# A change to a kernel

A Trainium2 kernel in Tile. Each change is traced through the code before it is run; then its result is given, and at the end why.

## The inputs

From the reference program:

~~~python
D_MODEL = 1024
BATCH = 1
SEQ = 256
DEPTH = 2
DEC_BATCH = 8
DEC_SEQ = 1
PAST_LEN = 256
PAGE_SIZE = 128
HEAD_DIM = 64
MIX_WIDTH = D_MODEL
A_HEADS = (MIX_WIDTH // 2) // HEAD_DIM
A_WIDTH = A_HEADS * HEAD_DIM
B_WIDTH = MIX_WIDTH - A_WIDTH
B_GROUPS = 4
B_GROUP_DIM = B_WIDTH // B_GROUPS
CHUNK = 128
MOBA_BLOCK = 256
MOBA_TOPK = 3
ROPE_THETA = 500000.0
ROPE_DIMS = HEAD_DIM // 4
C_HEADS = (MIX_WIDTH // 2) // HEAD_DIM
C_WIDTH = C_HEADS * HEAD_DIM
D_WIDTH = MIX_WIDTH - C_WIDTH
POOL_WINDOWS = (2, 4, 8, 16)
POOL_GROUPS = len(POOL_WINDOWS)
POOL_GROUP_DIM = D_WIDTH // POOL_GROUPS
POOL_STATE = max(POOL_WINDOWS) - 1
Q_BLOCK = 128
D_FF = ((8 * D_MODEL // 3 + 255) // 256) * 256
CONV_W = 3
EPS = 1e-6
kernel_name = "moba_gmlp_stickbreaking_pool_convffn_step"
~~~

The reference program's inputs, by name, type and shape:

~~~text
x_prompt: float32 [1, 256, 1024]
x_sample: float32 [8, 1, 1024]
cache_l0_kv: float32 [20, 128, 2, 8, 64]
cache_l1_kv: float32 [20, 128, 2, 8, 64]
page_table: int32 [8, 2]
state_l1_pool: float32 [8, 15, 512]
state_ffn_conv: float32 [2, 8, 2, 2816]
l0_norm: float32 [1024]
l0_w_in: float32 [1024, 2560]
l0_sgu_gain: float32 [512]
l0_sgu_w: float32 [4, 128, 128]
l0_sgu_b: float32 [4, 128]
l0_w_out: float32 [1024, 1024]
l1_norm: float32 [1024]
l1_w_in: float32 [1024, 2048]
l1_pool_w: float32 [4, 128, 128]
l1_pool_scale: float32 [512]
l1_w_out: float32 [1024, 1024]
ffn_norm: float32 [2, 1024]
ffn_w_gate: float32 [2, 1024, 2816]
ffn_w_up: float32 [2, 1024, 2816]
ffn_conv_w: float32 [2, 3, 2816]
ffn_conv_b: float32 [2, 2816]
ffn_w_down: float32 [2, 2816, 1024]
final_norm: float32 [1024]
~~~

## The kernel

This version passes the check below. Parts that the changes do not touch are left out, as marked.

~~~python
from contextlib import ExitStack
import numpy as np
import concourse.bass as bass
import concourse.tile as tile
from concourse import mybir
from concourse._compat import with_exitstack
F32 = mybir.dt.float32
F32R = mybir.dt.float32r
BF16 = mybir.dt.bfloat16
I32 = mybir.dt.int32
AF = mybir.ActivationFunctionType
ALU = mybir.AluOpType
AX = mybir.AxisListType
PSUM = bass.MemoryType.PSUM
P = 128
D = 1024
KD = D // P
SEQ = 256
NS = 8
T = SEQ + NS
HD = 64
NH = 8
PAST = 256
PAGE = 128
NPG = PAST // PAGE
NPHYS = 20
SPE = 4
DFF = 2816
NF = DFF // P
EPS = 1e-6
MMB = 4
KQ = 5
WARM = 18
TW = 272
TF = 80
TG = ((0, TF), (TF, T))
YD = ((0, 0, 4, 4), (0, 4, 8, 8), (1, 2, 4, 4), (1, 0, 2, 0), (1, 4, 6, 6), (1, 6, 8, 7))
NEG = -1e30
SCALE = HD ** -0.5
POOLW = (2, 4, 8, 16)
NST = 15
def _split_order(ms, ks, group):
    half = len(ks) // 2
    out = []
    head, rest = ms[:group], ms[group:]
    for part in (ks[:half], ks[half:]):
        for m in head:
            out += [(m, k) for k in part]
    for m in rest:
        out += [(m, k) for k in ks]
    return out
OPEN = (KD - 2) * NF + 14
def _phases():
# ... lines 54 to 63 left out
    ph = []
    for l, ins in enumerate((in0, in1)):
        ph.append((f"in{l}", _split_order(ins, k8, 4) if l else q0 + [(m, k) for m in in0[4:] for k in k8]))
        ph.append((f"out{l}", _split_order(m8, kb, 4)))
        ph.append((f"ff{l}", _split_order(ff, k8, 4)))
        dn = [(m, k) for m in m8 for k in kd[m[1] % 2]]
        if l:
            dn.insert(OPEN, dn.pop((KD - 1) * NF))
        ph.append((f"dn{l}", dn))
    return ph
_PHASES = _phases()
_NB = sum(len(o) for _, o in _PHASES)
AHEAD = _NB - KD * NF + OPEN
C8 = 6
_CHUNKS = [8] * C8 + [16] * ((_NB - 8 * C8) // 16)
assert sum(_CHUNKS) == _NB
_COLS = {"in0": {"q": 0, "k": 4, "v": 8, "bu": 12, "bv": 16}, "in1": {"q": 0, "k": 4, "v": 8, "u": 12}}
def _pack_weights(w_in0, w_out0, w_in1, w_out1, gate, up, down):
    def blocks(w):
        kt, mt = w.shape[0] // P, w.shape[1] // P
        return w.reshape(kt, P, mt, P).transpose(2, 0, 1, 3).reshape(mt * kt, P, P), kt
# ... lines 85 to 88 left out
    for name, w in mats.items():
        b, kts[name] = blocks(w)
        base[name] = n
        parts.append(b)
        n += b.shape[0]
    allb = np.concatenate(parts)
# ... lines 95 to 109 left out
_FIRST = [((0, 2), (0, 1)), ((2, 4), (1, 1)), ((4, 8), (1, 2)), ((8, 12), (2, 3)), ((12, 16), (3, 4)), ((0, 0), (4, 5)), ((0, 0), (5, 8))]
def _first_cols(i):
    (b, e), (m, n) = _FIRST[i]
    return (KD if i == 0 else 0), (e - b) * P, (n - m) * T
def _pack_first(gain, x, chunks):
    w = np.concatenate([c.reshape(P, -1) for c in chunks[:2]], 1)
    rows = []
    for i, ((b, e), (m, n)) in enumerate(_FIRST):
        rows.append(np.concatenate(([gain] if i == 0 else []) + [w[:, b * P:e * P], x[:, m:n].reshape(P, -1)], 1).reshape(-1))
    return np.concatenate(rows)
_VEC = {}
def _vec_layout():
    o = 0
    for n, w in (("n1", 8), ("f0", 8), ("f1", 8), ("fin", 8), ("sg", 4), ("ps", 4),
                 ("cw", 2 * 3 * NF), ("cb", 2 * NF), ("w00", 4), ("b00", 4)):
        _VEC[n] = (o, w)
        o += w
    return o
_NVEC = _vec_layout()
_CST = {}
def _consts():
    f = np.float32
    parts = []
    def add(name, a):
        full = np.zeros((P, a.shape[1]), f)
        full[: a.shape[0]] = a
        _CST[name] = (sum(x.shape[1] for x in parts), a.shape[1])
        parts.append(full)
# ... lines 138 to 142 left out
    C, S = np.ones((P, T), f), np.zeros((P, T), f)
# ... lines 144 to 148 left out
    _EDGE = np.zeros((P, 384), f)
    _EDGE[r[1:], r[1:]], _EDGE[r, 2 * P + r] = 1, 1
    _ROPE = np.ascontiguousarray(np.concatenate([C, S], 1))
# ... lines 152 to 158 left out
    add("icnt", np.concatenate([np.tile((f(1) / np.minimum(np.arange(16) + 1, w).astype(f))[None, :], (P, 1)) for w in POOLW], 1))
    return np.ascontiguousarray(np.concatenate(parts, 1))
_CST_ARR = _consts()
_INS = [
# ... lines 163 to 167 left out
_OUTS = [
# ... lines 169 to 173 left out
def tile_decoder_step(ctx: ExitStack, tc: tile.TileContext, a):
# ... lines 175 to 179 left out
        def keep(i):
            return tc.keep_in_program_order(i) if fixed[0] else i
        def matmul(self, *x, **k):
            return self.keep(nc.tensor.matmul(*x, **k))
        def transpose(self, *x, **k):
            return self.keep(nc.tensor.transpose(*x, **k))
    pe = TensorE()
    con = ctx.enter_context(tc.tile_pool(name="con", bufs=1))
    rawp = ctx.enter_context(tc.tile_pool(name="rawp", bufs=3))
    wsp = ctx.enter_context(tc.tile_pool(name="wsp", bufs=4))
    up = ctx.enter_context(tc.tile_pool(name="up", bufs=27))
    pp = ctx.enter_context(tc.tile_pool(name="pp", bufs=6))
    sm = ctx.enter_context(tc.tile_pool(name="sm", bufs=3))
    drp = ctx.enter_context(tc.tile_pool(name="drp", bufs=1, space=bass.MemoryType.DRAM))
    psm = ctx.enter_context(tc.tile_pool(name="psm", bufs=MMB, space=PSUM))
    psa = ctx.enter_context(tc.tile_pool(name="psa", bufs=8 - MMB, space=PSUM))
    def f4(name, shape=(P, 4, T), dt=F32):
        return up.tile(list(shape), dt, tag="u", name=name)
    def mv(name):
        return [f4(f"{name}_{x}", (P, 4, TW), F32R) for x in "hl"]
    def hl(tiles, k):
        return tiles[k // 4][0][:, k % 4, :T], tiles[k // 4][1][:, k % 4, :T]
    def at(name):
        return psa.tile([P, 512], F32, tag="at", name=name)
    X = con.tile([P, KD, T], F32, name="X")
    VEC = con.tile([P, _NVEC], F32, name="VEC")
    CST = con.tile([P, _CST_ARR.shape[1]], F32, name="CST")
    PT = con.tile([1, NS * NPG], I32, name="PT")
    con.tile([P, 24], F32, name="room")
    CSTATE = con.tile([P, 2, 2, NF, NS], F32, name="CSTATE")
    C0 = con.tile([P, 2, NF, NS], F32, name="C0")
    PALL = con.tile([P, 4, NS, 16], F32, name="PALL")
    def mmb(name):
        return psm.tile([P, 512], F32, tag="mm", name=name)
    def vec(n):
        o, w = _VEC[n]
        return VEC[:, o:o + w]
    def cst(n):
        o, w = _CST[n]
        return CST[:, o:o + w]
# ... lines 220 to 226 left out
    NT = _NB // 8
    raws, splits = {}, {}
    issued = [None]
    def late(dst, src):
        issued[0] = tc.keep_in_program_order(nc.sync.dma_start(dst, src))
    def behind(i, j):
        tc.add_manual_dep(i.ins, j.ins.name, mybir.DependencyInfo(mybir.DependencyClass.NoSync, mybir.DependencyReason.DATA), reason="order")
    def wtiles(tt):
        return [wsp.tile([P, 8 * P], F32R, tag=f"w{x}", name=f"w{x}{tt}") for x in "hl"]
    def raw(ci):
        if ci not in raws:
            n = _CHUNKS[ci] * P
            r = f4(f"raw{ci}", (P, n)) if ci < C8 else rawp.tile([P, n], F32, tag="raw", name=f"raw{ci}")
            o = (coff[ci] - 16) * P * P
            raws[ci] = r
            src = a["w"][o:o + P * n].rearrange("(p f) -> p f", p=P)
            for e in range(0, n, n // 2 if ci == 2 else n):
                d = slice(e, e + (n // 2 if ci == 2 else n))
                late(r[:, d], src[:, d])
        return raws[ci]
    LOOK, ahead = 3, {}
    pos = [0]
    def split(t):
        for tt in range(len(splits), min(t + (2 if t in (3, 20, 21, 108) else LOOK), NT - 1) + 1):
            ci = chunk_of[tt]
            for c in range(ci, min(ci + 3, len(_CHUNKS))):
                raw(c)
            o = (tt * 8 - coff[ci]) * P
            src = raws[ci][:, o:o + 8 * P]
            h, l = splits[tt] = wtiles(tt)
            for i, j in zip((s.activation(h, src, AF.Copy), v.tensor_tensor(l, src, h.bitcast(F32), ALU.subtract)), ahead.pop(tt, ())):
                behind(i, j)
        return splits[t]
# ... lines 260 to 263 left out
    def within(i, j):
        for f in inner.pop((i, j), ()):
            f()
    def run(order, rhs, evac, hooks=None):
        hooks = sorted((hooks or {}).items())
        n = 0
        seen, left, ps = {}, {}, {}
        for m, k in order:
            left[m] = left.get(m, 0) + 1
        for m, k in order:
            i = pos[0]
            pos[0] += 1
            h, l = split(i // 8)
            c = (i % 8) * P
            if m not in ps:
                ps[m] = opened[m] = at(f"mm{i}") if i in spare else psm.tile([P, 512], F32, tag="mm", name=f"mm{i}")
                first = True
            else:
                first = False
            left[m] -= 1
            o = ps[m][:, :T]
            xh, xl = rhs(m, k)
            free = i >= AHEAD and m == ("o", KD - 1)
            pe.matmul(o, h[:, c:c + P], xh, start=first, stop=False, skip_group_check=free)
            if i < 4 * KD:
                four.append((o, h[:, c:c + P], l[:, c:c + P], xh, xl, m if left[m] == 0 else None))
                if len(four) == 4:
                    if i == 3:
                        turns = ((2, 0), (2, 1), (4, 0), (4, 1), (4, 2), (4, 3), (2, 2), (2, 3))
                    else:
                        turns = [(x, f) for x in ((4, 2) if i // 4 in (KQ - 1, KQ + 1, KQ + 2) else (2, 4)) for f in range(4)]
                    for j, (x, f) in enumerate(turns):
                        b, wh, wl, xh, xl, d = four[f]
                        pe.matmul(b, wl if x == 2 else wh, xh if x == 2 else xl, start=False, stop=d is not None and j > 3)
                    for b, _, _, _, _, d in four:
                        if d is not None:
                            evac(d, b)
                    four.clear()
            else:
                within(i, 0)
                pe.matmul(o, h[:, c:c + P], xl, start=False, stop=False, skip_group_check=free)
                within(i, 1)
                pe.matmul(o, l[:, c:c + P], xh, start=False, stop=left[m] == 0, skip_group_check=free)
                if left[m] == 0:
                    evac(m, o)
            n += 1
            while hooks and n >= round(8 * (hooks[0][0] + 1)):
                for f in hooks.pop(0)[1]:
                    f()
    orders = dict(_PHASES)
    regs = []
    def page_regs(n):
        i = len(regs)
        loads, vals = nc.values_load_multi_w_load_instructions(PT[0:1, i:i + n], [mybir.EngineType.SP], min_val=0, max_val=NPHYS - 1)
        for x in loads:
            behind(x, issued[0])
        regs.extend(vals)
    CS = f4("ropecs", (P, 2, T))
# ... lines 322 to 345 left out
    GAIN = first[0][0]
# ... lines 347 to 353 left out
    ones = con.tile([P, P], F32, name="ones")
    v.memset(ones, 1.0)
    onesr = con.tile([P, P], F32R, name="onesr")
    g.tensor_copy(onesr, ones)
    epst = con.tile([P, 1], F32, name="epst")
    v.memset(epst, EPS)
    def operand_tile(dst, m, src, gain, pin=False):
        h, l = dst[0][:, m % 4, :T], dst[1][:, m % 4, :T]
        i = s.activation(h, src, AF.Copy, scale=gain)
        j = v.scalar_tensor_tensor(l, src, gain, h.bitcast(F32), ALU.mult, ALU.subtract)
        if pin:
            tc.keep_in_program_order(i)
            tc.keep_in_program_order(j)
    class Norm:
        def __init__(self, name, two=False):
            self.name, self.two, self.last = name, two, []
            self.acc = None
            self.seeded = False
        def seed(self, x):
            self.acc, self.seeded = x, True
        def add(self, m, src=None):
            q = sm.tile([P, T], F32, tag="sq", name=f"sq_{self.name}{m}")
# ... lines 376 to 382 left out
            elif m == (0 if self.seeded else 1):
                n = sm.tile([P, T], F32, tag="acc", name=f"acc_{self.name}", bufs=2)
# ... lines 385 to 388 left out
        def finish(self, pin=False, cut=False, inv=False):
            if not cut:
                return rstd_of([self.acc] + self.last, 1.0 / D, self.name, pin, eps=not self.seeded)
            return rstd_of(cut_sum(self.acc, self.name), 1.0 / D, self.name, pin, w=onesr, inv=inv)
    cast = [None]
    def cut_sum(x, name, e=g, pin=False):
        if name in ("f0", "n1", "f1"):
            h, l = [pp.tile([P, 384], F32R, tag="p", name=f"acc{c}_{name}")[:, o:o + T] for c, o in (("h", 24), ("l", 16))]
        else:
            h, l = [sm.tile([P, T], F32R, tag="rz", name=f"acc{c}_{name}", bufs=4) for c in "hl"]
        cast[0] = s.activation(h, x, AF.Copy)
        if pin:
            tc.keep_in_program_order(cast[0])
            return [h, l], lambda: tc.keep_in_program_order(v.tensor_tensor(l, x, h.bitcast(F32), ALU.subtract))
        e.tensor_tensor(l, x, h.bitcast(F32), ALU.subtract)
        return [h, l]
    def rstd_of(parts, scale, name, pin=False, bank=None, w=None, inv=False, eps=True):
        p = (bank or at)(f"ns_{name}")
        for i, x in enumerate(parts):
            mm = pe.matmul(p[:, :T], ones if w is None else w, x, start=i == 0, stop=i == len(parts) - 1)
            if pin:
                tc.keep_in_program_order(mm)
        R = sm.tile([P, T], F32, tag="R", name=f"R_{name}", bufs=2)
        if inv:
            L = sm.tile([P, T], F32, tag="rinv", name=f"L_{name}", bufs=1)
# ... lines 414 to 418 left out
    def rstd_from(p, scale, name, eps=True, R=None):
        if R is None:
            R = sm.tile([P, T], F32, tag="R", name=f"R_{name}", bufs=2)
        s.activation(R, p[:, :T], AF.Ln, bias=epst if eps else 0.0, scale=scale)
        last[0] = s.activation(R, R, AF.Exp, scale=-0.5)
        return R
    last, held_by = [None], [None]
    def halves(h, l, src, pin=False):
        i = s.activation(h, src, AF.Copy)
        if pin:
            tc.keep_in_program_order(i)
        held_by[0] = v.tensor_tensor(l, src, h.bitcast(F32), ALU.subtract)
    def page_list(cache, name, turned=None):
        tiles, todo = [], []
        def load(i):
            if i % NPG == 0:
                tiles.append(f4(f"{name}_{i}", (P, NPG, 512)))
            src = cache if turned is None or i < NPG * SPE else turned
            late(tiles[i // NPG][:, i % NPG, :], src[bass.ds(regs[i], 1), :, :].rearrange("o p f -> (o p) f"))
        return tiles, [lambda i=i: load(i) for i in range(NS * NPG)]
    def drip_of(todo, n):
        def f():
            for _ in range(min(n, len(todo))):
                todo.pop(0)()
        return f
    def sample_z(name):
        qz = f4(f"qz_{name}", (P, 4, NS, 32))
        g.memset(qz, 0.0)
        return qz
    def sample_q(qz, q4, copy):
        flat = qz.rearrange("p t s c -> p t (s c)")
        for c in range(2):
            b = 64 * c
            copy(flat[b:b + 64, :, c::34], q4[b:b + 64, :, SEQ:T])
        return qz
    def sample_score(ps, qz, kt, seqs):
        for sq in seqs:
            for t in range(4):
                pe.matmul(ps[32 * t:32 * t + 32, :PAST].rearrange("p (g k) -> p g k", g=NPG), qz[:, t, sq, :],
                          kt[sq][:, :, t * P:(t + 1) * P], start=sq == 0, stop=sq == NS - 1, skip_group_check=True)
    def to_pz(src, fn):
        for pg in range(NPG):
            x = src[:, pg * P:(pg + 1) * P].rearrange("p (t x) -> p t x", x=32)[:, :, :2 * NS].rearrange("p t (s c) -> p t s c", c=2)
            s.activation(PZ[:, pg, :, 0:NH].rearrange("p s (t c) -> p t s c", c=2), x[:, :, :SPE], fn)
    def sample_av(st, pz, vtiles, name):
        pv = at(f"pv_{name}")
        for pg in range(NPG):
            for sq in range(SPE):
                pe.matmul(pv[32 * sq:32 * sq + 32, :], pz[:, pg, sq, :], vtiles[sq][:, pg, :],
                          start=pg == 0, stop=pg == NPG - 1, skip_group_check=True)
        s.activation(st["msk"], pv, AF.Copy)
    def sample_out(msk, name):
        out = []
        ps = [at(f"po_{name}{r}") for r in range(2)]
        for t in range(4):
            for r, po in enumerate(ps):
                o, a0 = (HF - 2) * t, r * HF
                pe.transpose(po[:, o:o + HF], msk[a0:a0 + HF, t * P:(t + 1) * P], ident[a0:a0 + HF, a0:a0 + HF])
        for r, po in enumerate(ps):
            for c in range(2):
                out.append((64 * c, r, po[64 * c:64 * c + 64, c:c + 4 * HF:NH].rearrange("p (t s g) -> p t s g", t=4, s=2)[:, :, :, 0:2]))
        return out
    def of_half(x, r):
        return x.rearrange("p t (g r s) -> p t r s g", g=2, r=2)[:, :, r]
    def spread_of(name, st, pr, vtiles):
        zd = drp.tile([2 * (NS - SPE), 4, PAST], F32, name=f"zd_{name}")
        spread = {}
        def store():
            for t in range(4):
                late(zd[:, t], st[pr][32 * t + 2 * SPE:32 * t + 2 * NS, :PAST])
            st["osam"] = sm.tile([P, 4, NS], F32, tag="osam", name=f"osam_{name}", bufs=1)
        def load(i):
            pb = spread[i] = f4(f"pb{i}_{name}", (P, 4, PAST))
            for c in range(2):
                late(pb[64 * c:64 * c + 64], zd[2 * i + c].unsqueeze(0).to_broadcast([64, 4, PAST]))
        def value(n, then=None):
            i, t = n // 4, n % 4
            x = spread[i][:, t, :].rearrange("p (g k) -> p g k", g=NPG)
            j = v.tensor_tensor_reduce(out=x, in0=x, in1=vtiles[SPE + i][:, :, t * P:(t + 1) * P], scale=1.0, scalar=0.0,
                                       op0=ALU.mult, op1=ALU.add, accum_out=st["osam"][:, t, SPE + i:SPE + i + 1])
            tc.keep_in_program_order(j)
            if n == 15 and then is not None:
                ahead[then] = cast[0], j
        return store, load, value
    PZ = con.tile([P, NPG, SPE, 32], F32, name="PZ")
    g.memset(PZ, 0.0)
    qz0 = sample_z("l0")
    HF = P // 2
    def turn(blocks, name, bank=None):
        ps = [(bank or at)(f"{name}_{r}") for r in range(2)]
        for i, x in enumerate(blocks):
            for r, p in enumerate(ps):
                a0 = r * HF
                pe.transpose(p[:, i * HF:(i + 1) * HF], x[a0:a0 + HF, :], ident[a0:a0 + HF, a0:a0 + HF])
        return ps
    def v_turn(vt, src, ts, name, bank=None, e=None):
        n = len(ts)
        ps = turn([src[:, t, kb * P:(kb + 1) * P] for kb in range(2) for t in ts], f"vtp_{name}{ts[0]}", bank)
        for r, p in enumerate(ps):
            d, x = vt.rearrange("p b (t r d) -> p b t r d", r=2, d=HF)[:, :, ts[0]:ts[0] + n, r, :], p[:, :2 * n * HF].rearrange("p (b t d) -> p b t d", b=2, t=n)
            if (e[r] if isinstance(e, tuple) else e) is v:
                held_by[0] = v.tensor_copy(d, x)
            else:
                s.activation(d, x, AF.Copy)
    def p_turn(dst, ws, name, pin=False, e=None, after=None, bank=None):
        ps = turn([w[:, i * P:(i + 1) * P] for w in ws for i in range(3)], name, bank)
        for r, p in enumerate(ps):
            d, x = dst.rearrange("p h (i r d) -> p (h i) r d", r=2, d=HF)[:, :, r, :], p[:, :6 * HF].rearrange("p (x d) -> p x d", d=HF)
            i = v.tensor_copy(d, x) if e is v else s.activation(d, x, AF.Copy)
            held_by[0] = i
            if pin:
                tc.keep_in_program_order(i)
            if after is not None:
                behind(i, after)
    def av(pav, vt, w, h):
        o = pav[64 * (h % 2):64 * (h % 2) + 64, :SEQ]
        pe.matmul(o, vt[:, 0, h * HD:(h + 1) * HD], w[:, :SEQ], start=True, stop=False)
        pe.matmul(o[:, P:], vt[:, 1, h * HD:(h + 1) * HD], w[:, SEQ:], start=False, stop=True)
    def gelu_set():
        tc.keep_in_program_order(s.preload_act_table_set("gelu_apprx_tanh_and_others"))
    def sigmoid_set():
        tc.keep_in_program_order(s.preload_act_table_set("sigmoid_and_others"))
    def lnexp():
        tc.keep_in_program_order(s.preload_act_table_set("natural_log_exp_and_others"))
    class Hooks(dict):
        def at(self, n, f, *args):
            self.setdefault(n, []).append(lambda: f(*args))
    def conv_prep(l):
        cw = vec("cw")
        w = lambda i: cw[:, (l * 3 + i) * NF:(l * 3 + i + 1) * NF].unsqueeze(2).to_broadcast([P, NF, NS])
        t = sm.tile([P, NF, NS], F32, tag="cprep", name=f"cprep{l}", bufs=1)
        g.tensor_tensor(C0[:, l], CSTATE[:, l, 0], w(0), ALU.mult)
        g.tensor_tensor(t, CSTATE[:, l, 1], w(1), ALU.mult)
        g.tensor_tensor(C0[:, l], C0[:, l], t, ALU.add)
        nc.sync.dma_start(a[f"cs{l}"], CSTATE[:, l, 1])
    def ffn(l, xg, R, down_evac, hooks=None):
        cw, cb = vec("cw"), vec("cb")
        wc = lambda i, j: cw[:, (l * 3 + i) * NF + j:(l * 3 + i) * NF + j + 1]
        cvo = sm.tile([P, NF, 10], F32, tag="cvo", name=f"cvo{l}", bufs=1)
        act = [mv(f"a{l}_{i}") for i in range((NF + 3) // 4)]
        half = {}
        def evac(m, o):
            n, j = m
            if n == "g":
                wk = f4(f"wk{l}_{j}", (P, 2, T))
                C = wk[:, 0, :]
                G = wk[:, 1, :]
# ... lines 566 to 575 left out
            else:
                wk = half.pop(j)
                C, A = wk[:, 0, :], wk[:, 1, :]
# ... lines 579 to 586 left out
    def residual(gain, name, operand=True, R=None, plain=False):
        xg = [mv(f"xg_{name}{i}") for i in range(2)] if operand else None
        nrm = Norm(name, not operand)
        def evac(m, o):
            m = m[1]
            if R is not None and not plain:
                z = sm.tile([P, T], F32, tag="rz", name=f"z_{name}{m}", bufs=4)
# ... lines 594 to 605 left out
    def pick(xg):
        return lambda m, k: hl(xg, k)
    def sub(ph, names):
        return [(m, k) for m, k in orders[ph] if m[0] in names]
# ... lines 610 to 612 left out
    def square(m):
        tc.keep_in_program_order(s.activation(sqw[m // 4][:, m % 4, :], xin[m], AF.Square))
    for tt in range(2):
        splits[tt] = wtiles(tt)
    def part(i, eng):
        (b, e), _ = _FIRST[i]
        h, l = [w[:, (b % 8) * P:(b % 8) * P + (e - b) * P] for w in splits[b // 8]]
        src = first[i][1]
        tc.keep_in_program_order(s.activation(h, src, AF.Copy) if eng is s else v.tensor_copy(h, src))
        return lambda: tc.keep_in_program_order(v.tensor_tensor(l, src, h.bitcast(F32), ALU.subtract))
    def whole(tt, cut=(0, 8)):
        if tt not in splits:
            splits[tt] = wtiles(tt)
        c = slice(cut[0] * P, cut[1] * P)
        h, l = [x[:, c] for x in splits[tt]]
        ci = chunk_of[tt]
        o = (tt * 8 - coff[ci]) * P
        src = raws[ci][:, o + c.start:o + c.stop]
        tc.keep_in_program_order(s.activation(h, src, AF.Copy))
        tc.keep_in_program_order(v.tensor_tensor(l, src, h.bitcast(F32), ALU.subtract))
    def operand(m):
        operand_tile(xg[m // 4], m, xin[m], GAIN[:, m:m + 1], pin=True)
# ... lines 635 to 653 left out
    add = lambda o, x, y: tc.keep_in_program_order(v.tensor_tensor(o, x, y, ALU.add))
# ... lines 655 to 662 left out
    R0, held = [], []
    def norm0():
        p = at("ns_n0")
        def one(i):
            tc.keep_in_program_order(pe.matmul(p[:, :T], onesr, x0[i], start=i == 0, stop=i == 1))
        blk(38, one, 0)
        blk(40, one, 1)
        blk(40, lambda: root0(p))
    def root0(p):
        R = rstd_from(p, 1.0 / D, "n0")
        R0.append(R)
        for m, o in held[:4]:
            tc.keep_in_program_order(in0_evac(m, o))
        for i in range(2):
            j = tc.keep_in_program_order(v.tensor_tensor(rope[:, i, :], CS[:, i, :], R, ALU.mult))
        ahead[8] = last[0], j
        for m, o in held[4:]:
            in0_evac(m, o)
    maskb0 = con.tile([P, 384], BF16, name="maskb0")
    g.memset(maskb0[:, P:SEQ], 0.0)
    def masks():
        for b in (0, SEQ):
            tc.keep_in_program_order(s.activation(maskb0[:, b:b + P], cst("m0"), AF.Copy))
# ... lines 686 to 688 left out
    def in0_evac(m, o):
# ... lines 690 to 693 left out
        if n in "qk":
            d = (q4 if n == "q" else k4)[:, t, :]
            z = sm.tile([P, T], F32, tag="rz", name=f"rz_{n}{t}", bufs=4)
# ... lines 697 to 709 left out
    vtiles, vload = page_list(a["vp0"], "V0", a["vt0"])
    st0 = {}
    vt = f4("vt0", (P, 2, 512))
    catA, catB = mv("catA0"), mv("catB0")
    def heads(t):
        return [(q4[b:b + 64, t, :], k4[b:b + 64, t, :]) for b in (0, 64)]
    def s_qk(t):
        pss, hd = [(mmb if t == 2 else at)(f"S0_{2 * t + i}") for i in range(2)], heads(t)
        for ps, (qh, kh) in zip(pss, hd):
            tc.keep_in_program_order(pe.matmul(ps[:, 0:P], qh[:, 0:P], kh[:, 0:P], start=True, stop=False, skip_group_check=True))
        for ps, (qh, kh) in zip(pss, hd):
            tc.keep_in_program_order(pe.matmul(ps[:, P:384], qh[:, P:SEQ], kh[:, 0:SEQ], start=False, stop=True, skip_group_check=True))
        if t == 3:
            for u in range(2):
                s_tr(u)
        for i, ps in enumerate(pss):
            s_soft(2 * t + i, ps)
    def s_soft(h, ps):
        st = sm.tile([P, 4], F32, tag="st", name=f"st0_{h}")
        pr = pp.tile([P, 384], F32, tag="p", name=f"p0_{h}")
        for i, c in enumerate((slice(0, P), slice(P, 384))):
            v.tensor_tensor_reduce(out=pr[:, c], in0=ps[:, c], in1=maskb0[:, c], scale=-1.0, scalar=-NEG, op0=ALU.add, op1=ALU.min, accum_out=st[:, i:i + 1])
        for i, c in enumerate((slice(0, P), slice(P, 384))):
            e = s.activation(pr[:, c], pr[:, c], AF.Exp, bias=st[:, i:i + 1], scale=-1.0, accum_out=st[:, 2 + i:3 + i])
            st0["exp", h, i] = e
# ... lines 735 to 737 left out
        v.tensor_scalar(pr[:, 0:P], pr[:, 0:P], st[:, 2:3], None, ALU.mult)
        s.activation(pr[:, P:384], pr[:, P:384], AF.Copy, scale=st[:, 3:4])
        st0["p", h] = pr
    def s_tr(t):
        pT = st0["pT", t] = f4(f"pT0_{t}", (P, 2, 384))
        p_turn(pT, [st0.pop(("p", 2 * t + i)) for i in range(2)], f"pt0_{t}", e=v if t > 1 else s, after=cast[0] if t < 2 else None, bank=mmb if t == 1 else None)
    def s_av(t):
        w = st0.pop(("pT", t))
        pav = at(f"pav0_{t}")
        for hh in range(2):
            av(pav, vt, w[:, hh, :], 2 * t + hh)
        halves(catA[0][:, t, :SEQ], catA[1][:, t, :SEQ], pav[:, :SEQ])
    L1 = PAST + 1
    def sm_soft():
        own = sm.tile([P, 4, 32], F32, tag="own", name="own", bufs=1)
# ... lines 753 to 757 left out
        for t in range(4):
            pe.matmul(pS[32 * t:32 * t + 32, PAST:L1], own[:, t, :], ones[:, 0:1], start=True, stop=True, skip_group_check=True)
        st = sm.tile([P, 2], F32, tag="sts", name="sts", bufs=1)
        ahead[19] = st0["mu"], v.tensor_reduce(st[:, 0:1], pS[:, :L1], AX.X, ALU.max, negate=True)
        pr = pp.tile([P, L1], F32, tag="p", name="psamp")
        s.activation(pr, pS[:, :L1], AF.Exp, bias=st[:, 0:1], accum_out=st[:, 1:2])
        v.reciprocal(st[:, 1:2], st[:, 1:2])
        v.tensor_scalar(pr, pr, st[:, 1:2], None, ALU.mult)
        ow = sm.tile([P, 4 * NS], F32, tag="ow", name="ow", bufs=1)
        v.tensor_scalar(ow, cst("sm"), pr[:, PAST:L1], None, ALU.mult)
        st0["ps"], st0["ow"] = pr, ow
    def sm_tr():
        pr = st0["ps"]
        pP = mmb("pP")
        for pg in range(NPG):
            pe.transpose(pP[:, pg * P:(pg + 1) * P], pr[:, pg * P:(pg + 1) * P], ident)
        to_pz(pP, AF.Copy)
        pO = mmb("pO")
        pe.matmul(pO[:, :4 * NS], cst("hs"), st0["ow"], start=True, stop=True)
        ob = sm.tile([P, 4, NS], F32, tag="ob", name="ob", bufs=1)
        s.activation(ob, pO[:, :4 * NS].rearrange("p (t s) -> p t s", s=NS), AF.Copy)
        st0["ob"] = ob
        st0["msk"] = f4("msk0", (P, 512))
    def sm_out():
        ob = st0["ob"]
        v.tensor_tensor(ob, ob, v4[:, :, SEQ:T], ALU.mult)
        for b, r, po in sample_out(st0["msk"], "l0"):
            s.activation(of_half(st0["osam"][b:b + 64], r)[..., 0:1], po[..., 0:1], AF.Copy)
    def sm_cut():
        osam = st0["osam"]
        v.tensor_tensor(osam, osam, st0["ob"], ALU.add)
        halves(catA[0][:, :, SEQ:T], catA[1][:, :, SEQ:T], osam)
    sguc = f4("sguc", (P, 2, 4, P))
    def sgu_load():
        late(sguc[:, 0], a["sguw"].rearrange("p (g t) -> p g t", t=P))
        late(sguc[:, 1], a["sgub"].rearrange("p (g t) -> p g t", t=P))
    def sgu_mask():
        tril = sm.tile([P, P], F32, tag="tril", name="tril", bufs=1)
        tc.keep_in_program_order(v.tensor_scalar(tril, cst("m0"), 0.0, None, ALU.is_lt))
        v.tensor_tensor(tril, tril, ident, ALU.add)
        g.tensor_tensor(sguc[:, 0], sguc[:, 0], tril.unsqueeze(1).to_broadcast([P, 4, P]), ALU.mult)
    def sum4(e, t4, name):
        acc = sm.tile([P, T], F32, tag="acc", name=name, bufs=2)
        tc.keep_in_program_order(e.tensor_tensor(acc, t4[:, 0, :], t4[:, 1, :], ALU.add))
        e.tensor_tensor(acc, acc, t4[:, 2, :], ALU.add)
        st0["sum"] = e.tensor_tensor(acc, acc, t4[:, 3, :], ALU.add)
        return acc
    SUM1, SUM2 = v, v
    def gm_first():
        gelu_set()
        tc.keep_in_program_order(s.activation(bv4, bv4, AF.Gelu_apprx_tanh))
        lnexp()
    def gm_mean():
        st0["acc"] = cut_sum(sum4(SUM1, bv4, "bsum"), "bsum")
    def gm_var():
        pmu = mmb("pmu")
        for i, x in enumerate(st0["acc"]):
            pe.matmul(pmu[:, :T], onesr, x, start=i == 0, stop=i == 1)
        mu = sm.tile([P, T], F32, tag="sq", name="mu")
        i = s.activation(mu, pmu[:, :T], AF.Copy, scale=1.0 / 512)
        st0["mu"] = i
        behind(st0["exp", 5, 0], i)
# ... lines 820 to 824 left out
    def gm_norm():
        Rb = rstd_of(st0["acc"], 1.0 / 512, "sgu", bank=mmb, w=onesr)
        for t in range(4):
            v.scalar_tensor_tensor(bv4[:, t, :], bv4[:, t, :], vec("sg")[:, t:t + 1], Rb, ALU.mult, ALU.mult)
        bvn = sm.tile([P, 4, NS], F32, tag="bvn", name="bvn", bufs=1)
        g.tensor_copy(bvn, bv4[:, :, SEQ:T])
        st0["bvn"] = bvn
        st0["vgt"] = f4("vgt", (P, 2, 512))
    def gm_tr():
        v_turn(st0["vgt"], bv4, range(4), "sgu", mmb, v)
    def gm_own():
        wide = lambda n: vec(n).unsqueeze(2).to_broadcast([P, 4, NS])
        bs = bv4[:, :, SEQ:T]
        g.tensor_tensor(bs, bs, wide("w00"), ALU.mult)
        g.tensor_tensor(bs, bs, wide("b00"), ALU.add)
    def gm_gate(t):
        pf = (at if t == 3 else mmb)(f"pf{t}")
        for c in range(2):
            pe.matmul(pf[:, c * P:(c + 1) * P], st0["vgt"][:, c, t * P:(t + 1) * P], sguc[:, 0, t, :], start=True, stop=True)
        v.tensor_tensor(bv4[:, t, :SEQ].rearrange("p (c t) -> p c t", c=2), pf[:, :SEQ].rearrange("p (c t) -> p c t", c=2),
                        sguc[:, 1, t, :].unsqueeze(1).to_broadcast([P, 2, P]), ALU.add)
        v.tensor_tensor(bu4[:, t, :], bu4[:, t, :], bv4[:, t, :], ALU.mult)
        halves(catB[0][:, t, :T], catB[1][:, t, :T], bu4[:, t, :])
    def gm_gelu():
        i = s.preload_act_table_set("gelu_apprx_tanh_and_others")
        tc.keep_in_program_order(i)
        behind(i, last[0])
        tc.keep_in_program_order(s.activation(bu4, bu4, AF.Gelu_apprx_tanh))
    hk = Hooks()
    fixed[0] = True
    blk = lambda b, f, *x: hk.at(b / 8 - 1, f, *x)
    def sm_q():
        st0["qz"] = sample_q(qz0, q4, lambda o, i: s.activation(o, i, AF.Copy))
    def sm_score():
        st0["sc"] = mmb("sc0")
        sample_score(st0["sc"], st0["qz"], ktiles, range(NS))
    def hold(tt):
        ahead[tt] = cast[0], held_by[0]
    def late_x(m):
        late(X[:, m, :], a["x"].rearrange("p (m t) -> p m t", t=T)[:, m, :])
# ... lines 865 to 889 left out
    blk(144, hold, 21)
    blk(152, gm_own)
    for t in range(4):
        blk(152, gm_gate, t)
    blk(152, hold, 22)
    blk(159, lambda: sample_av(st0, PZ, vtiles, "l0"))
    blk(156, lambda: late(a["bvn"], st0["bvn"]))
    sm_store, sm_load, sm_value = spread_of("l0", st0, "ps", vtiles)
    blk(134, sm_store)
    for i, b in enumerate((136.0, 136.0, 138.0, 138.0)):
        blk(b, sm_load, i)
    for i in range(16):
        blk(160, sm_value, i)
    run(orders["in0"], pick(xg), in0_evac, hk)
    nc.sync.dma_start(a["v0"], v4)
    hk = Hooks()
    blk(4, sm_out)
    blk(4, lambda: v_turn(vt, v4, range(4), "v0", e=s))
    blk(4, sm_cut)
    blk(4, hold, 23)
    blk(15, hold, 24)
    for t in range(4):
        blk(9, s_av, t)
    blk(24, lnexp)
    blk(20, lambda: late(CSTATE, a["cstate"].rearrange("p (l i j s) -> p l i j s", l=2, i=2, j=NF)))
    for l in range(2):
        blk(40, conv_prep, l)
    xg, nrm, evac = residual(vec("f0"), "f0")
    run(orders["out0"], pick([catA, catB]), evac, hk)
    fixed[0] = False
    R = nrm.finish(cut=True)
    gelu_set()
    xg1, nrm1, evac = residual(vec("n1"), "n1", R=R)
    ktiles, kload = page_list(a["kt1"], "K1")
    vtiles, vload = page_list(a["vp1"], "V1", a["vt1"])
    hk = Hooks()
    for n in range(8):
        hk.at(n, drip_of(kload, 2))
    ffn(0, xg, R, evac, hk)
    late(PALL, a["pstate"].rearrange("p (g s i) -> p g s i", g=4, s=NS))
# ... lines 930 to 935 left out
    plp = sm.tile([P, 4, NST], F32, tag="plp", name="plp", bufs=1)
    icnt = cst("icnt").rearrange("p (g i) -> p g i", g=4)
    st1 = {}
    qz1 = sample_z("l1")
    early = []
    def norm1():
        x = cut_sum(nrm1.acc, "n1")
        p = at("ns_n1")
        R1.append(None)
        def one(i):
            pe.matmul(p[:, :T], onesr, x[i], start=i == 0, stop=i == 1)
        def last_one():
            nonlocal R
            one(1)
            R = rstd_from(p, 1.0 / D, "n1")
            sigmoid_set()
            R1[0] = R
            for m, o in early:
                in1_evac(m, o)
# ... lines 955 to 959 left out
    keeps = [con.tile([P, 385], F32, name=f"keep{i}") for i in range(2)]
# ... lines 961 to 963 left out
    def stick(w, z, t):
        n, keep = 384, keeps[t % 2]
        for a0, a1 in ((1, P), (P + 1, n)):
            s.activation(keep[:, a0:a1], z[:, a0:a1], AF.Sigmoid, scale=-1.0)
        s.activation(w, z, AF.Sigmoid)
        v.tensor_tensor_scan(keep[:, 1:n][:, ::-1], keep[:, 1:n][:, ::-1], edge[:, 1:][:, ::-1], 0.0, ALU.mult, ALU.max)
        v.tensor_tensor(w, w, keep[:, 1:], ALU.mult)
    def stick_all(w, z):
        n = PAST
        keep = pp.tile([P, n], F32, tag="p", name="keep_s")
        s.activation(keep, z, AF.Sigmoid, scale=-1.0)
        s.activation(w, z, AF.Sigmoid)
        v.tensor_tensor_scan(keep[:, ::-1], keep[:, ::-1], edge[:, P:P + 1].to_broadcast([P, n]), 1.0, ALU.mult, ALU.max)
        v.tensor_tensor(w[:, :n - 1], w[:, :n - 1], keep[:, 1:], ALU.mult)
    def z_qk(t):
        pss = [at(f"Z1_{2 * t + i}") for i in range(2)]
        hd = [(q4[b:b + 64, t, :], k4[b:b + 64, t, :]) for b in (0, 64)]
        for ps, (qh, kh) in zip(pss, hd):
            pe.matmul(ps[:, 0:P], qh[:, 0:P], kh[:, 0:P], start=True, stop=False, skip_group_check=True)
        for ps, (qh, kh) in zip(pss, hd):
            pe.matmul(ps[:, P:384], qh[:, P:SEQ], kh[:, 0:SEQ], start=False, stop=True, skip_group_check=True)
        for i, ps in enumerate(pss):
            w = st1["w", 2 * t + i] = pp.tile([P, 384], F32, tag="p", name=f"w1_{2 * t + i}")
            stick(w, ps[:, :384], 2 * t + i)
        if t == 3:
            lnexp()
    def z_tr(t, pin=False):
        pT = st1["pT", t] = f4(f"pT1_{t}", (P, 2, 384))
        p_turn(pT, [st1.pop(("w", 2 * t + hh)) for hh in range(2)], f"pt1_{t}", pin)
    def z_av(t):
        pav, pT = at(f"pav1_{t}"), st1.pop(("pT", t))
        for hh in range(2):
            av(pav, vt, pT[:, hh, :], 2 * t + hh)
        halves(catA[0][:, t, :SEQ], catA[1][:, t, :SEQ], pav[:, :SEQ])
    def zs_q():
        st1["qz"] = sample_q(qz1, q4, v.tensor_copy)
    def zs_score():
        ps = at("sc1")
        sample_score(ps, st1["qz"], ktiles, range(NS))
        w = st1["zs"] = pp.tile([P, PAST], F32, tag="p", name="zs")
        stick_all(w, ps[:, :PAST])
    def zs_tr():
        pP = mmb("pP1")
        for pg in range(NPG):
            pe.transpose(pP[:, pg * P:(pg + 1) * P], st1["zs"][:, pg * P:(pg + 1) * P], ident)
        to_pz(pP, AF.Copy)
        st1["msk"] = f4("msk1", (P, 512))
    def zs_out():
        osam = st1["osam"]
        for b, r, po in sample_out(st1["msk"], "l1"):
            v.tensor_copy(of_half(osam[b:b + 64], r)[..., 0:1], po[..., 0:1])
        halves(catA[0][:, :, SEQ:T], catA[1][:, :, SEQ:T], osam, True)
    PW = 16
    U, A, B = [f4(f"pool{x}", (P, 4, PW + SEQ)) for x in "uab"]
    for z in (U, A, B):
        g.memset(z[:, :, 0:PW], 0.0)
    pl = f4("pl")
    def pool_in(t, o):
        v.tensor_tensor(U[:, t, PW:], o[:, :SEQ], R[:, :SEQ], ALU.mult)
        v.tensor_tensor(PALL[:, t, :, NST], o[:, SEQ:T], R[:, SEQ:T], ALU.mult)
    def pool_sum():
        g.tensor_copy(plp, U[:, :, PW + SEQ - NST:])
        src = U
        for t, W in enumerate(POOLW):
# ... lines 1028 to 1031 left out
            hd = sm.tile([P, 16], F32, tag="hd", name=f"hd{t}", bufs=2)
            v.tensor_tensor(hd[:, :W], src[:, t, PW:PW + W], icnt[:, t, :W], ALU.mult)
            v.tensor_tensor(pl[:, t, :W], hd[:, :W], U[:, t, PW:PW + W], ALU.subtract)
            ss = sm.tile([P, NS], F32, tag="ss", name=f"ss{t}", bufs=2)
            v.tensor_reduce(ss, PALL[:, t, :, 16 - W:16], AX.X, ALU.add)
            v.scalar_tensor_tensor(pl[:, t, SEQ:T], ss, 1.0 / W, PALL[:, t, :, NST], ALU.mult, ALU.subtract)
    def pool_cut():
        st1["pw"] = f4("pwr", (P, 2, 4, P), F32R)
        st1["pl"] = mv("plr")
        for src, h, l in ((pw, st1["pw"][:, 0], st1["pw"][:, 1]), (pl, *(i[:, :, :T] for i in st1["pl"]))):
            s.activation(h, src, AF.Copy)
            v.tensor_tensor(l, src, h.bitcast(F32), ALU.subtract)
    def pool_mix(t):
        pm = mmb(f"pm{t}")
        w = [st1["pw"][:, i, t, :] for i in range(2)]
        x = [i[:, t, :T] for i in st1["pl"]]
        for i, j in ((0, 0), (0, 1), (1, 0)):
            pe.matmul(pm[:, :T], w[i], x[j], start=i + j == 0, stop=i == 1)
        hh, ll = catB[0][:, t, :T], catB[1][:, t, :T]
        gs = vec("ps")[:, t:t + 1]
        s.activation(hh, pm[:, :T], AF.Copy, scale=gs)
        i = v.scalar_tensor_tensor(ll, pm[:, :T], gs, hh.bitcast(F32), ALU.mult, ALU.subtract)
        if t == 3:
            ahead[111] = cast[0], i
    def in1_evac(m, o):
        n, t = m
        if R1 == [None]:
            early.append((m, o))
            return
        if n == "q":
            v.scalar_tensor_tensor(q4[:, t, :], o, SCALE, R, ALU.mult, ALU.mult)
        elif n == "u":
            pool_in(t, o)
        else:
            v.tensor_tensor((k4 if n == "k" else v4)[:, t, :], o, R, ALU.mult)
    hk = Hooks()
    fixed[0] = True
    blk = lambda b, f, *x: hk.at(b / 8 - 1, f, *x)
    blk(19, norm1)
    blk(33, pool_sum)
    for n in range(8):
        blk(40 + 8 * n, drip_of(vload, 2))
    blk(72, zs_q)
    blk(80, z_qk, 0)
    blk(80, zs_score)
    blk(93, zs_tr)
    zs_store, zs_load, zs_value = spread_of("l1", st1, "zs", vtiles)
    blk(90, zs_store)
    for i, b in enumerate((98.0, 100.0, 102.0, 106.0)):
        blk(b, zs_load, i)
    for i, b in enumerate((107.0, 107.0, 110.0, 112.0, 112.0, 112.0, 112.0, 114.0, 116.0, 120.0, 120.0, 127.9, 127.9, 127.9, 127.9, 127.9)):
        blk(b, zs_value, i, 113)
    blk(93, z_qk, 1)
    blk(93, z_tr, 0)
    blk(105, z_tr, 1, True)
    blk(105, z_qk, 2)
    blk(105, lambda: sample_av(st1, PZ, vtiles, "l1"))
    blk(117, z_qk, 3)
    blk(117, z_tr, 2)
    blk(84, late, a["poolp"], plp)
    blk(84, late, a["pools"], PALL)
    blk(112, late, a["k1"], k4)
    blk(74, pool_cut)
    for i, b in enumerate((109, 111, 113, 115)):
        blk(b, pool_mix, i)
    blk(117, lambda: v_turn(vt, v4, range(0, 2), "v1", mmb))
    run(orders["in1"], pick(xg), in1_evac, hk)
    hk = Hooks()
    blk(6, z_tr, 3, True)
    blk(6, lambda: v_turn(vt, v4, range(2, 4), "v1", mmb))
    blk(6, zs_out)
# ... lines 1103 to 1108 left out
    R, RI = nrm.finish(cut=True, inv=True)
    gelu_set()
    _, nrm, evac = residual(vec("fin"), "fin", operand=False, R=R, plain=True)
    def over_r(m):
        if m == 0:
            E = sm.tile([P, T], F32, tag="rz", name="eps_r", bufs=4)
            s.activation(E, RI, AF.Square, scale=(EPS * D / P) ** 0.5)
            nrm.seed(E)
        tc.keep_in_program_order(v.tensor_tensor(X[:, m, :], X[:, m, :], RI, ALU.mult))
    def add_x():
        o = opened["o", KD - 1][:, :T]
        tc.keep_in_program_order(v.tensor_tensor(o, o, X[:, KD - 1, :], ALU.add))
    hk = Hooks()
    for m in range(KD):
        hk.at(((m - (m == KD - 1)) * NF + 8) / 8 - 1, over_r, m)
    hk.at((OPEN + 1) / 8 - 1, add_x)
    HV = [slice(*c) for c in TG]
    fin4 = f4("fin4", (P, 2, T))
    keep = tc.keep_in_program_order
    def end(o):
        for c in HV:
            keep(s.activation(fin4[:, 0, c], o[:, c], AF.Square))
        keep(v.tensor_scalar(X[:, KD - 1, :], o, vec("fin")[:, KD - 1:KD], None, ALU.mult))
    ffn(1, xg, R, evac, hk)
    ns = [at(f"ns_end{i}") for i in range(2)]
    for i, c in enumerate(HV):
        keep(pe.matmul(ns[i][:, c], ones, nrm.acc[:, c], start=True, stop=False))
    for i, c in enumerate(HV):
        keep(pe.matmul(ns[i][:, c], ones, fin4[:, 0, c], start=False, stop=True))
    r = fin4[:, 1, :]
    for i, c in enumerate(HV):
        keep(s.activation(fin4[:, 0, c], ns[i][:, c], AF.Ln, bias=0.0, scale=1.0 / D))
        if i:
# ... lines 1142 to 1145 left out
    Y = []
    for i, (h, m, e, x) in enumerate(YD):
        n = TG[h][1] - TG[h][0]
        y = f4(f"yo{i}", (P, e - m, n))
        for q, b, c, w in ((v, m, x, ns[h]), (g, x, e, r)):
            if b < c:
                keep(q.tensor_tensor(y[:, b - m:c - m], X[:, b:c, HV[h]], w[:, HV[h]].unsqueeze(1).to_broadcast([P, c - b, n]), ALU.mult))
        Y.append(y)
    for i, (h, m, e, x) in enumerate(YD):
        keep((s if x < e else nc.sync).dma_start(out[h][:, m:e, :], Y[i]))
def _lay(inp):
# ... lines 1157 to 1160 left out
    vecs = {"n1": col(f["l1_norm"]), "f0": col(f["ffn_norm"][0]), "f1": col(f["ffn_norm"][1]),
            "fin": col(f["final_norm"]), "sg": col(f["l0_sgu_gain"]), "ps": col(f["l1_pool_scale"]),
            "cw": col(f["ffn_conv_w"].reshape(-1)), "cb": col(f["ffn_conv_b"].reshape(-1)),
            "w00": np.tile(f["l0_sgu_w"][:, 0, 0][None, :], (P, 1)), "b00": np.tile(f["l0_sgu_b"][:, 0][None, :], (P, 1))}
    ws = _pack_weights(f["l0_w_in"], f["l0_w_out"], f["l1_w_in"], f["l1_w_out"], f["ffn_w_gate"], f["ffn_w_up"], f["ffn_w_down"])
    xt = x.T.reshape(KD, P, T).transpose(1, 0, 2)
    return {
# ... lines 1168 to 1180 left out
        "sgub": np.tile(f["l0_sgu_b"].reshape(1, 512), (P, 1)),
        "poolw": f["l1_pool_w"].transpose(1, 0, 2).reshape(P, 512),
    }
def kernel(**inputs):
# ... lines 1185 to 1189 left out
    for n, arr in lay.items():
        arr = np.ascontiguousarray(arr)
        arrays["in_" + n] = arr
        aps[n] = nc.dram_tensor("in_" + n, arr.shape, mybir.dt.from_np(arr.dtype), kind="ExternalInput").ap()
    for n, shape in _OUTS:
        aps[n] = nc.dram_tensor("out_" + n, shape, F32, kind="ExternalOutput").ap()
# ... lines 1196 to 1201 left out
    def kv(k, w):
        st = np.stack([o[k].transpose(2, 1, 0).reshape(T, NH, HD), o[w].transpose(2, 1, 0).reshape(T, NH, HD)], 1)
        return st[None, :SEQ], st[SEQ:, None]
# ... lines 1205 to 1218 left out
~~~

## The check

Each version is built for the chip and then run in the instruction-level simulator with its race detector on. The run must end, and the outputs must be finite and agree with the reference within bounds. A version can fail by a data race, a semaphore race, a deadlock, NaN or inf, wrong values, a read of memory that it has not written, or a refusal by the build. The simulator fills memory that was never written with NaN and refuses most reads of bytes that still belong to an earlier tile. Tile gives a tile its slot at its first write; tiles of one tag take their slots in the order in which the code first writes them, while other ready work may be reordered; a deadlock over slots is found when the kernel is built.

## Change 1, to the kernel above

~~~diff
--- before.py
+++ after.py
@@ -24,7 +24,7 @@
 PAGE = 128
 NPG = PAST // PAGE
 NPHYS = 20
-SPE = 4
+SPE = 2
 DFF = 2816
 NF = DFF // P
 EPS = 1e-6
@@ -464,22 +464,21 @@
         pv = at(f"pv_{name}")
         for pg in range(NPG):
             for sq in range(SPE):
-                pe.matmul(pv[32 * sq:32 * sq + 32, :], pz[:, pg, sq, :], vtiles[sq][:, pg, :],
-                          start=pg == 0, stop=pg == NPG - 1, skip_group_check=True)
+                j = 32 * (NPG * sq + pg)
+                pe.matmul(pv[j:j + 32, :], pz[:, pg, sq, :], vtiles[sq][:, pg, :], start=True, stop=True, skip_group_check=True)
         s.activation(st["msk"], pv, AF.Copy)
     def sample_out(msk, name):
-        out = []
-        ps = [at(f"po_{name}{r}") for r in range(2)]
+        part = sm.tile([P, 4, SPE, NPG], F32, tag="part", name=f"part_{name}", bufs=1)
+        ps = [at(f"po_{name}{r}") for r in range(SPE)]
         for t in range(4):
             for r, po in enumerate(ps):
                 o, a0 = (HF - 2) * t, r * HF
                 pe.transpose(po[:, o:o + HF], msk[a0:a0 + HF, t * P:(t + 1) * P], ident[a0:a0 + HF, a0:a0 + HF])
         for r, po in enumerate(ps):
             for c in range(2):
-                out.append((64 * c, r, po[64 * c:64 * c + 64, c:c + 4 * HF:NH].rearrange("p (t s g) -> p t s g", t=4, s=2)[:, :, :, 0:2]))
-        return out
-    def of_half(x, r):
-        return x.rearrange("p t (g r s) -> p t r s g", g=2, r=2)[:, :, r]
+                b = 64 * c
+                s.activation(part[b:b + 64, :, r, :], po[b:b + 64, c:c + 4 * HF:NH].rearrange("p (t s g) -> p t s g", t=4, s=2)[..., 0], AF.Copy)
+        return part
     def spread_of(name, st, pr, vtiles):
         zd = drp.tile([2 * (NS - SPE), 4, PAST], F32, name=f"zd_{name}")
         spread = {}
@@ -497,7 +496,7 @@
             j = v.tensor_tensor_reduce(out=x, in0=x, in1=vtiles[SPE + i][:, :, t * P:(t + 1) * P], scale=1.0, scalar=0.0,
                                        op0=ALU.mult, op1=ALU.add, accum_out=st["osam"][:, t, SPE + i:SPE + i + 1])
             tc.keep_in_program_order(j)
-            if n == 15 and then is not None:
+            if n == 4 * (NS - SPE) - 1 and then is not None:
                 ahead[then] = cast[0], j
         return store, load, value
     PZ = con.tile([P, NPG, SPE, 32], F32, name="PZ")
@@ -781,8 +780,8 @@
     def sm_out():
         ob = st0["ob"]
         v.tensor_tensor(ob, ob, v4[:, :, SEQ:T], ALU.mult)
-        for b, r, po in sample_out(st0["msk"], "l0"):
-            s.activation(of_half(st0["osam"][b:b + 64], r)[..., 0:1], po[..., 0:1], AF.Copy)
+        part = sample_out(st0["msk"], "l0")
+        v.tensor_tensor(st0["osam"][:, :, :SPE], part[..., 0], part[..., 1], ALU.add)
     def sm_cut():
         osam = st0["osam"]
         v.tensor_tensor(osam, osam, st0["ob"], ALU.add)
@@ -896,10 +895,12 @@
     blk(156, lambda: late(a["bvn"], st0["bvn"]))
     sm_store, sm_load, sm_value = spread_of("l0", st0, "ps", vtiles)
     blk(134, sm_store)
-    for i, b in enumerate((136.0, 136.0, 138.0, 138.0)):
+    for i, b in enumerate((136.0,136.0,136.0,136.0,153.0,153.0)):
         blk(b, sm_load, i)
-    for i in range(16):
-        blk(160, sm_value, i)
+    late_values = (158,158,158,158,160,160,160,160,160,160,160,160,160,160,160,160,160,160,160,160,160,160,160,160)
+    for i, b in enumerate(late_values):
+        if b <= 160:
+            blk(b, sm_value, i)
     run(orders["in0"], pick(xg), in0_evac, hk)
     nc.sync.dma_start(a["v0"], v4)
     hk = Hooks()
@@ -907,6 +908,9 @@
     blk(4, lambda: v_turn(vt, v4, range(4), "v0", e=s))
     blk(4, sm_cut)
     blk(4, hold, 23)
+    for i, b in enumerate(late_values):
+        if b > 160:
+            blk(b - 160, sm_value, i)
     blk(15, hold, 24)
     for t in range(4):
         blk(9, s_av, t)
@@ -1010,8 +1014,8 @@
         st1["msk"] = f4("msk1", (P, 512))
     def zs_out():
         osam = st1["osam"]
-        for b, r, po in sample_out(st1["msk"], "l1"):
-            v.tensor_copy(of_half(osam[b:b + 64], r)[..., 0:1], po[..., 0:1])
+        part = sample_out(st1["msk"], "l1")
+        v.tensor_tensor(osam[:, :, :SPE], part[..., 0], part[..., 1], ALU.add)
         halves(catA[0][:, :, SEQ:T], catA[1][:, :, SEQ:T], osam, True)
     PW = 16
     U, A, B = [f4(f"pool{x}", (P, 4, PW + SEQ)) for x in "uab"]
@@ -1077,9 +1081,9 @@
     blk(93, zs_tr)
     zs_store, zs_load, zs_value = spread_of("l1", st1, "zs", vtiles)
     blk(90, zs_store)
-    for i, b in enumerate((98.0, 100.0, 102.0, 106.0)):
+    for i, b in enumerate((91.0,91.0,92.0,106.0,118.0,118.0)):
         blk(b, zs_load, i)
-    for i, b in enumerate((107.0, 107.0, 110.0, 112.0, 112.0, 112.0, 112.0, 114.0, 116.0, 120.0, 120.0, 127.9, 127.9, 127.9, 127.9, 127.9)):
+    for i, b in enumerate((107,110,112,112,112,113,114,116,116,116,116,116,117,117,120,120,120,120,127.9,127.9,127.9,127.9,127.9,127.9)):
         blk(b, zs_value, i, 113)
     blk(93, z_qk, 1)
     blk(93, z_tr, 0)
~~~

### Trace

1. Hunks in order.
- `SPE` 4 to 2: shape of `PZ` (P,2,2,32), `to_pz` slice, `page_list` source choice (`i < NPG * SPE`), `zd` rows 12, six spread tiles under tag "u".
- `sample_av`: each (sq, pg) gets its own 32 partitions of `pv`, each matmul with start and stop.
- `sample_out`: new SBUF tile `part` (tag "part", bufs 1), `range(SPE)` banks of tag "at", four ScalarE copies; `of_half` is removed.
- `value`: the last index becomes 23.
- `sm_out`, `zs_out`: a VectorE add of `part[..., 0]` and `part[..., 1]` into `osam[:, :, :SPE]`.
- Layer 0 hooks: six loads (136 four times, 153 twice), 24 values (158 four times, then 160).
- Added loop for `b > 160`.
- Layer 1 hooks: six loads (91, 91, 92, 106, 118, 118), 24 values.

2. `sample_av`. `j = 32 * (NPG * sq + pg)` gives 0 (sq0,pg0), 64 (sq1,pg0), 32 (sq0,pg1), 96 (sq1,pg1). All four quadrants are written over 512 columns, so `s.activation(st["msk"], pv, AF.Copy)` reads a fully written bank. The Trainium skill, PSUM — Partial Sum Buffer, states that a first matmul clears the bits of the bank only on the quadrants it writes; nothing accumulates here. All four contract over 128 rows from partition 0, so they are column tiles, which may share a bank.

3. `PZ`. `to_pz` writes `PZ[:, pg, :, 0:NH]` as (p, t, s, c) with s = 2, from `x[:, :, :SPE]`; shapes agree. Columns 8 to 31 hold the zeros of `g.memset(PZ, 0.0)`. Row j + 2t + c of `pv` is head 2t + c.

4. `sample_out` indices. `ps` has two banks, as before. Half r of `msk` now holds sequence r: local row 32·pg + head. For t the transpose lands at columns 62t to 62t+63, so t=3 ends at 249. The view `c:c + 256:8` has 32 elements, split t=4, s=2, g=4; `[..., 0]` picks column c + 64t + 32s = 62t + (2t + c) + 32s. That is local row head + 32s, so s is the page. Does the overlap of transposes spoil a read column? Transpose t+1 overwrites local columns 62 and 63 of t; the largest local column read is 7 + 32 = 39. The largest absolute column is 1 + 192 + 32 = 225, inside the written range. Partitions 64c to 64c+63 are the dims of head 2t + c. `part[b:b + 64, :, r, :]` is (64, 4, 2) and matches.

5. `part` coverage. r in 0,1 and c in 0,1 write all 128 partitions and both sequences before the add. Both inputs of the add start at partition 0. The sum over the last axis is the sum over pages that PSUM formed before. In layer 1 the tag's single slot is free, its only reader being the layer 0 add.

6. `osam` coverage. The add writes columns 0 and 1; `value` writes `SPE + i` for i = n // 4 = 0 to 5, columns 2 to 7, each t. In layer 0 every value is at 158 or 160, so the `b > 160` loop registers nothing and all 24 are traced before `sm_cut`. Do hooks at 160 and 127.9 fire? in0 has 20·8 = 160 blocks; in1 has 128 and `round(127.9)` = 128. Both fire on the final block.

7. `zd`. `store` copies rows 32t+4 to 32t+15, 12 rows, into `zd[:, t]`. Row 32t + 2·sq + c follows from `flat[..., c::34]`. `load(i)` reads `zd[2 * i + c]`, at most 11, which is sequence 2 + i. The stores at 134 and 90 precede the first loads at 136 and 91.

8. Load before value. Layer 0: spreads 0 to 3 at 136, 4 and 5 at 153, first value at 158. Layer 1: spread 0 (91) is read at 107 to 112, spread 1 (91) at 112 to 116, spread 2 (92) at 116, spread 3 (106) at 117 to 120, spread 4 (118) at 120 and 127.9, spread 5 (118) at 127.9. Every `spread[i]` exists in time.

9. V pages in layer 1. `drip_of(vload, 2)` at 40 + 8n loads sequence n; sequence 7 at 96, before the first value at 107. Sequences 2 and 3 now come from `turned`, indexed by `regs[i]` over all physical pages, the layout that `in1=vtiles[SPE + i][:, :, t * P:(t + 1) * P]` expects. The layer 0 drip hooks lie in lines left out.

10. Does `_consts` or `_lay` depend on `SPE`? Both are partly left out. The printed uses of `cst("sm")` and `cst("hs")` carry no `SPE`.

11. `ahead[113]`. It is set at n = 23, at block 128 of in1, the same point as n = 15 before; it is popped by a later `split`, unchanged in timing.

12. Slots of tag "u" (27), layer 0. Can a first write wait for a release that lies behind it? `fixed[0]` is true, so TensorE keeps program order, and `late` fixes the SP order. Live after block 136 from the printed lines: `xg` 4 (read until 160), `vtiles` 8, q4, k4, v4, bu4, bv4 5, `vt`, `catA`, `catB` up to 5 once written, `pT0` tiles up to 4 (popped only in out0), `sguc`, `vgt`, `msk0` 3, and the spreads. The raw sum passes 27, so several of these must be unwritten or released at that time; the hook positions that settle it (lines 865 to 889) are left out.

13. The difference alone. At 136 to 138 four spreads are live in both versions. At 153 two more are demanded. By then `gm_gate` at 152 has been traced, whose last reads release `vgt`, `sguc` and `bv4`, but it also first writes `catB` (two slots), which the old version needed too. The releases at 152 depend on nothing traced after 153, so loads 4 and 5 can take two of those slots. Spread 0 and `vtiles[2]` are released by the values at 158. The position 153, right after three releases, fits.

14. Layer 1 slots. Spreads 0 to 2 are taken at 91 and 92, earlier than before (98 to 102). Live then, taking v as already written: `xg1` 4, q, k, v 3, `vtiles` 7 with the eighth at 96, `plr` 2, `pwr` 1, three spreads, `msk1` and `pT1_0` at 93: 23 at 96. `ktiles` and `qz1` end at `zs_score` (80); U, A, B, `pl` end by 74. Then `pT1_1` (105) 24, spread 3 (106) 25, `catB` (109) 27; `msk1` stays until `zs_out`, and `vtiles` 0 and 1 go after `sample_av` at 105, giving 25. `k4` waits on 117. Spread 0 with `vtiles[2]` goes at 112, `plr` and `pwr` at 115, spreads 1 and 2 at 116. `vt`, `pT1_2` (117) and spreads 4 and 5 (118) then fit. The peak is 25 to 27, with no slack proven for unprinted tiles.

15. SP order. Loads at 91 wait on the store of `zs`, which depends on `stick_all` at 80; V loads at 96 behind them are needed at 107. No cycle appears. `part` adds 64 bytes a partition.

16. Forecast. Indices, coverage and PSUM use close in steps 2 to 9. The remaining risk is a slot deadlock on tag "u" (steps 13, 14), possible but not shown; next is SBUF space for `part`. The riskiest new access is the strided read of `po`, closed by `o = (HF - 2) * t`, which makes column c + 64t + 32s the right head and page. The version is expected to pass.

Verdict before the run: it passes the check (chance of passing: 62 in 100).

### Result

The version passed the check.

## Why change 1 passed

A near version deadlocked:

~~~text
DeadlockException: Deadlock detected!
Tile catB1_l_4178 (needed by I-4875, InstTensorScalarPtr from kernel.py::1057) is waiting for a slot of tag 'u' of pool 'up' (bufs=27); all of that tag's slots are held by V1_10_4582, V1_12_4674, V1_14_4755, V1_4_4470, V1_6_4505, V1_8_4538, catB1_h_4177, edge_4184, k4b_4172, msk1_4709, pT1_0_4728, pT1_1_4807, pb0_l1_4769, pb1_l1_4772, pb2_l1_4781, pb3_l1_4851, pb4_l1_4857, pb5_l1_4860, plr_h_4557, plr_l_4558, pwr_4556, q4b_4171, v4b_4173, xg_n10_h_1851, xg_n10_l_1852, xg_n11_h_1853, xg_n11_l_1854.
[cut]
~~~

From that version to this one:

~~~diff
--- before.py
+++ after.py
@@ -1082,5 +1082,5 @@
     zs_store, zs_load, zs_value = spread_of("l1", st1, "zs", vtiles)
     blk(90, zs_store)
-    for i, b in enumerate((98.0,98.0,100.0,106.0,107.0,107.0)):
+    for i, b in enumerate((91.0,91.0,92.0,106.0,118.0,118.0)):
         blk(b, zs_load, i)
     for i, b in enumerate((107,110,112,112,112,113,114,116,116,116,116,116,117,117,120,120,120,120,127.9,127.9,127.9,127.9,127.9,127.9)):
~~~

The tightest place that a run exposes is tag "u" (`bufs=27`) in layer 1, where `SPE = 2` raises the spread tiles from four to six. The check's rule decides it: a tile takes its slot at its first write, and a deadlock over slots is found at the build.

The near version loads spreads 4 and 5 at 107. Its message lists 27 holders: six V1 tiles, six `pb` tiles, four `xg_n1` tiles, `q4b`, `k4b`, `v4b`, `plr_h`, `plr_l`, `pwr`, `pT1_0`, `pT1_1`, `msk1`, `edge` and `catB1_h`. `catB1_l`, first written by the `scalar_tensor_tensor` of `pool_mix` at block 109, would be the 28th. The earliest release, `pb0_l1` with `V1_4`, needs the pinned values at 110 and 112, likely ordered behind that VectorE write; the message is cut and does not show the cycle.

The line `(91.0,91.0,92.0,106.0,118.0,118.0)` moves both loads to 118. At 109 the count is 25 plus `catB1_l`, 26. By 116, spreads 0 to 2 with their V tiles (six) and `plr_h`, `plr_l`, `pwr` are released, leaving 17. Spread 4 is first read at 120, so 118 is early enough. The earlier loads at 91 and 92 were not run apart from this move. The pass is a simulator result; a chip run is not shown.

The trace in hindsight. Step 14 decided it by counting layer 1 slots, but it omitted `edge`, which the message shows under tag "u". It also counted `msk1` from its `f4` call in `zs_tr` at 93, although the tile takes its slot at its first write, the ScalarE copy of `sample_av` at 105. At 96 the two slips cancel, but `v4b`, first written after block 104, is counted too, so "23 at 96" should be 22, and "giving 25" at block 109 is 26. Step 13's "three releases" is four: `gm_gate` also makes the last printed read of `bu4`. Step 15's "needed at 107" is false: the loads at 96 are sequence 7, read with spread 5 at 127.9. Steps 9, 10, 12 and 13 rested on left-out lines, and step 13's "fits" was a guess. The pass settles both slot doubts, room for `part`, and the strided read of `po` for these inputs.

To carry over. When a change adds tiles to a shared tag and reschedules their loads, count the live tiles at every first write, both halves of an `mv` pair included, and check that each added load sits after the releases it needs and before its first read.
